# A change to a kernel

A Trainium2 kernel in raw Bass. Each change is traced through the code before it is run; then its result is given, and at the end why.

## The inputs

From the reference program:

~~~python
D_MODEL = 1024
BATCH = 1
SEQ = 256
DEPTH = 1
HEAD_DIM = 64
RWKV_HEADS = 12
RWKV_WIDTH = RWKV_HEADS * HEAD_DIM
DECAY_LORA = 64
ICLR_LORA = 64
GATE_LORA = 128
ATTN_GROUPS = ((128, 1), (512, 4), (2048, 16))
HEADS_PER_GROUP = 4
ATTN_HEADS = HEADS_PER_GROUP * len(ATTN_GROUPS)
ATTN_WIDTH = ATTN_HEADS * HEAD_DIM
ATTN_OUT_WIDTH = HEADS_PER_GROUP * HEAD_DIM
ATTN_BLOCK = 128
ROPE_THETA = 10000.0
D_FF = -(-8 * D_MODEL // (3 * 256)) * 256
SHIFT_WIDTH = 3 * RWKV_WIDTH + DECAY_LORA + ICLR_LORA + GATE_LORA
IN_WIDTH = SHIFT_WIDTH + 3 * ATTN_WIDTH + 2 * D_MODEL
NORM_EPS = 1e-6
GN_EPS = 64e-5
DEPTH_2 = 2
HEAD_DIM_2 = D_MODEL // 16
NSA_HEADS = 8
NSA_KV_GROUPS = 2
FOX_HEADS = 4
MOBA_HEADS = 4
MIX_WIDTH = (NSA_HEADS + FOX_HEADS + MOBA_HEADS) * HEAD_DIM_2
ROPE_DIM = HEAD_DIM_2 // 4
ROPE_THETA_2 = 500000.0
CMP_LEN = 32
CMP_STRIDE = 16
CMP_HIDDEN = 4 * HEAD_DIM_2
SLC_LEN = 64
SLC_TOPN = 8
WIN = 512
MOBA_BLOCK = 256
MOBA_TOPK = 3
QBLOCK = 128
def setup_inputs(seed=0):
    out = dict(first_inputs(seed))
    for name, value in second_inputs(seed + 1).items():
        if name != "x":
            out[name + "_2"] = value
    return out
def setup_inputs(seed=0):
    import zlib
    import numpy as np
    out = dict(_drawn_inputs(seed))
    spreads = {}
    factors = {'g_post_mix': 3.297,
     'w2': 8.0,
     'k_k': 3.583,
     'k_a': 2.856,
     'lnx_w': 4.956,
     'lnx_b': 8.0,
     'g_pre_ffn': 2.757,
     'g_post_ffn': 4.017,
     'norm_g_2': 3.259,
     'b_ada_2': 5.547,
     'fox_fbias_2': 64.0,
     'cmp_pos_2': 6.478}
    for name, (base, spread) in spreads.items():
        noise = np.random.default_rng([zlib.crc32(name.encode()), seed]).standard_normal(out[name].shape)
        drawn = base * np.exp(spread * noise) if base else spread * noise
        out[name] = __import__('jax').numpy.asarray(drawn.astype(out[name].dtype))
    for name, factor in factors.items():
        out[name] = (out[name] * factor).astype(out[name].dtype)
    return out
~~~

## The kernel

This version passes the check below. Parts that the changes do not touch are left out, as marked.

~~~python
import math
from contextlib import ExitStack
import numpy as np
import concourse.bass as bass
from concourse import mybir
F32 = mybir.dt.float32
F32R = mybir.dt.float32r
I32 = mybir.dt.int32
ACT = mybir.ActivationFunctionType
ALU = mybir.AluOpType
AX = mybir.AxisListType
P = 128
D = 1024
S = 256
NT = S // P
# ... lines 16 to 18 left out
LAYERS = 2
HD = 64
SCALE = HD ** -0.5
RW = 768
# ... lines 23 to 27 left out
SLOT = 4096
SHIFT_TILES = 20
C = 64
# ... lines 31 to 36 left out
EARLY_WIDTHS = (("lora", 2 * RW), ("dilated", 3 * 384), ("score_mask", 5 * C),
                ("level1_t", C), ("levels_t", len(LEVELS) * C))
# ... lines 39 to 50 left out
CONST_AT, CONST_N = columns(CONST_WIDTHS)
EARLY_AT, EARLY_N = columns(EARLY_WIDTHS)
PARAM_AT, PARAM_N = columns(PARAM_WIDTHS)
# ... lines 54 to 56 left out
def constants():
    a, early = np.zeros((P, CONST_N), np.float32), np.zeros((P, EARLY_N - 2 * RW), np.float32)
    def put(name, value):
        at, w = CONST_AT[name] if name in CONST_AT else EARLY_AT[name]
        if name in EARLY_AT:
            early[:, at - 2 * RW:at - 2 * RW + w] = np.asarray(value, np.float32).reshape(P, w)
            return
        a[:, at:at + w] = np.asarray(value, np.float32).reshape(P, w)
# ... lines 65 to 78 left out
    put("ident_stack", (row % 64) == np.arange(64)[None, :])
# ... lines 80 to 89 left out
    put("dilated", np.concatenate(dil, 1))
    r, c = i[:, None] % C, np.arange(C)[None, :]
# ... lines 92 to 94 left out
    put("score_mask", np.concatenate([strict, incl, strict, incl, -1.0 * level(1, r, c)], 1))
    put("level1_t", -1.0 * level(1, c, r))
    put("levels_t", np.concatenate([level(b, c, r) for b in LEVELS], 1))
# ... lines 98 to 105 left out
    put("cmp_add", np.concatenate([np.where(m, 0, NEG) for m in cmp_ok], 1))
    put("cmp_keep", np.concatenate(cmp_ok, 1))
# ... lines 108 to 110 left out
def cols(v):
    return np.asarray(v).reshape(-1, P).T
def k_tiles(w):
    kdim, n = w.shape
    return np.ascontiguousarray(np.asarray(w).reshape(kdim // P, P, n).transpose(1, 0, 2).reshape(P, -1))
def chunked(w, width=512):
    return np.stack([k_tiles(w[:, j:j + width]) for j in range(0, w.shape[1], width)])
def rows_chunked(w):
    k, n = w.shape
    return np.ascontiguousarray(w.T.reshape(n // 512, 4, P, k).transpose(0, 2, 1, 3).reshape(n // 512, P, 4 * k))
def layout(inp):
    g = {k: np.asarray(v) for k, v in inp.items()}
    params = np.concatenate([
# ... lines 124 to 126 left out
        cols(g["a0"][0]), cols(g["k_k"][0]), cols(g["k_a"][0]), cols(g["r_k"][0].reshape(-1)),
        cols(g["lnx_w"][0]), cols(g["lnx_b"][0]),
    ], axis=1)
    assert params.shape == (P, PARAM_N)
    layers = np.stack([np.concatenate([
        cols(g["b_ada_2"][l]), cols(g["norm_g_2"][l].reshape(-1)), np.broadcast_to(g["fox_fbias_2"][l][None], (P, 4)),
        g["cmp_pos_2"][l].reshape(2, 16, 2, HD).transpose(2, 3, 0, 1).reshape(P, 32),
        k_tiles(g["cmp_w2_2"][l, 0]), k_tiles(g["cmp_w2_2"][l, 1])], 1) for l in (*range(LAYERS), LAYERS - 1)])
    const, early = constants()
# ... lines 136 to 138 left out
    first = np.concatenate([shift, q, k, v[:, :512]], 1)
    in2 = []
    for l in range(LAYERS):
        w = g["w_in_2"][l]
        nq = w[:, :512].reshape(D, 2, 4, HD).transpose(0, 2, 1, 3).reshape(D, 512)
        part = lambda a, b: w[:, a:b]
        chunks = [
            np.concatenate([part(512, 640), part(640, 768), part(768, 896), part(1024, 1152)], 1),
# ... lines 147 to 149 left out
            np.concatenate([part(896, 1024), part(1152, 1280), part(1816, 2072)], 1),
            np.concatenate([part(2588, 2844), part(1280, 1304), part(2072, 2076)], 1),
        ]
        in2.append(np.concatenate([k_tiles(c) for c in chunks], 1))
    w_out2 = g["w_out_2"].copy()
    w_out2[:, :512] = g["w_out_2"][:, :512].reshape(LAYERS, 2, 4, HD, D).transpose(0, 2, 1, 3, 4).reshape(LAYERS, 512, D)
    up = [g["w_ffn_in"][0]] + [g["ffn_w13_2"][l, f] for l in range(LAYERS) for f in range(2)]
    down = [g["w_ffn_out"][0]] + [g["ffn_w2_2"][l, f] for l in range(LAYERS) for f in range(2)]
    up = [w.reshape(D, 2, FC, 256).transpose(2, 0, 1, 3).reshape(FC, KD, P, 512).transpose(0, 2, 1, 3).reshape(FC, P, SLOT) for w in up]
    down = [w.reshape(FC, 2, P, D).transpose(0, 2, 1, 3).reshape(FC, P, 2 * D) for w in down]
    return {
        "const": const, "params": params, "layers": layers,
# ... lines 162 to 168 stand in the diff
        "in2": np.stack(in2),
        "cmp1": np.stack([k_tiles(g["cmp_w1_2"][l, i]) for l in range(LAYERS) for i in range(2)]),
        "w_out2": np.concatenate([chunked(w_out2[l]) for l in range(LAYERS)]),
    }
ADA1_CHUNKS, ADA2_CHUNKS = 12, 18
# ... lines 174 to 180 stand in the diff
MIX2_CHUNKS = 7
IN2_ORDER = (0, 4, 5, 1, 2, 3)
# ... lines 183 to 185 left out
        self.engine, self.sem, self.base, self.n = engine, sem, 0, 0
# ... lines 187 to 195 left out
def build(nc, T, out):
    with ExitStack() as ctx:
        def sb(name, shape, dt=F32):
            return ctx.enter_context(nc.sbuf_tensor(name, shape, dt))
        def sem(name):
            return ctx.enter_context(nc.semaphore(name))
        const = sb("const", [P, CONST_N])
        params = sb("params", [P, PARAM_N])
        x = sb("x_res", [P, NT, D])
        xn = sb("xn", [P, NT, D])
        hT = sb("hT", [P, KD, S])
        ring = sb("ring", [P, 2, SLOT])
        ring_down = sb("ring_down", [P, 2, 2 * D])
# ... lines 209 to 212 left out
        row = sb("row", [P, D])
        mod = sb("mod", [P, 72])
        mod_sums = sb("mod_raw", [P, 3 * 72 + 4])
        mod_raw, mod_raw_layers = mod_sums[:, 0:216].rearrange("p (l n) -> p l n", l=3), mod_sums[:, 72:220]
        mod_scale = sb("mod_scale", [P, 3, KD])
# ... lines 218 to 221 left out
        raw = sb("raw", [P, 3, S + 2])
# ... lines 223 to 226 left out
        c2_row = sb("c2_row", [P, D])
        sums = sb("ada_sums", [P, 2, 4])
        ARENA = 24064
        with nc.sbuf_tensor("split", [P, 18432], F32R) as split:
            pass
        arena = sb("arena", [P, ARENA])
# ... lines 233 to 239 left out
        lora = early[:, 0:2 * RW]
        def K(name, a=0, b=None):
            if name in EARLY_AT:
                at, w = EARLY_AT[name]
                return early[:, at + a:at + (w if b is None else b)]
            at, w = CONST_AT[name]
            return const[:, at + a:at + (w if b is None else b)]
        def PR(name, a=0, b=None):
            at, w = PARAM_AT[name]
            return params[:, at + a:at + (w if b is None else b)]
# ... lines 250 to 252 left out
        def places(start, *widths):
            out = []
            for w in widths:
                out.append(arena[:, start:start + w])
# ... lines 257 to 264 left out
        v1 = v1.rearrange("p (t n) -> p t n", t=NT)
# ... lines 266 to 271 left out
        inv_ns = [a.rearrange("p (m n) -> p m n", m=8) for a in (inv_n, raw[:].rearrange("p a n -> p (a n)")[:, 0:512])]
# ... lines 273 to 276 left out
        norm_kk = arena[:, Z2 + 4608:Z2 + 6144]
        dev, sq = places(Z2 + 6656, 1536, 1536)
        sig, merged = arena[:, Z2:Z2 + 4096], arena[:, Z2 + 4096:Z2 + 6144]
        ytmp = arena[:, Z2 + 6144:Z2 + 6656].rearrange("p (b n) -> p b n", b=2)
# ... lines 281 to 283 left out
        decays = [a.rearrange("p (w c n) -> p w c n", w=2, c=4) for a in (scratch[:, 512:512 + 520], early[:, EARLY_N:EARLY_N + 520])]
# ... lines 285 to 289 left out
        trans = pre_flat[:, 384:640].rearrange("p (w c n) -> p w c n", w=2, c=2)
        krs = [[a.rearrange("p (h k n) -> p h k n", h=2, k=2) for a in pair]
# ... lines 292 to 297 stand in the diff
        (cm2, v2, gh, ghrep, kcmp, vblk, csm, cpt, f_pos, f_neg, g2sig, ftmp, cst, gt) = places(
            0, 4096, 1592, 64, 256, 16, 512, 256, 256, 256, 256, 48, 48, 64, P)
        o2 = arena[:, 12288:14336]
        pb, pt = places(14336, 6 * 384, 4 * 384)
        zb, lf8 = places(18432, 1024, 256)
        v2 = v2.rearrange("p (t n) -> p t n", t=NT)
# ... lines 304 to 307 left out
        lf8 = lf8.rearrange("p (t n) -> p t n", t=2)
        pb = pb.rearrange("p (b n) -> p b n", b=6)
        pt = pt.rearrange("p (b n) -> p b n", b=4)
# ... lines 311 to 320 stand in the diff
        down_done = sem("down_done")
        half_done = sem("half_done")
# ... lines 323 to 339 left out
        mod_ready = sem("mod_ready")
# ... lines 341 to 344 left out
        ht_full = sem("ht_full")
# ... lines 346 to 357 left out
        fsd_ready = sem("fsd_ready")
        y_ready = sem("y_ready")
# ... lines 360 to 366 stand in the diff
        ym_read = sem("ym_read")
        ym_ready = sem("ym_ready")
# ... lines 369 to 382 left out
        kn_full = sem("kn_full")
        kn_clamped = sem("kn_clamped")
# ... lines 385 to 391 stand in the diff
        dve_prep = sem("dve_prep")
        tr_full = sem("tr_full")
# ... lines 394 to 400 stand in the diff
        p_full = sem("p_full")
        xy_ready = sem("xy_ready")
# ... lines 403 to 450 left out
        t_full = sem("t_full")
# ... lines 452 to 458 stand in the diff
            return 16 * (g // 2 + 1) + 8 * more
# ... lines 460 to 500 left out
        def _(sp):
            sp.dma_start(params[:], T["params"]).then_inc(s_params, 16)
            released = [None, None]
            def load(g, src, release):
                if released[0]:
                    wait(sp, *released[0])
                n = src.shape[-1]
                sp.dma_start(ring[:, g % 2, 0:n], src).then_inc(slot_full[g % 2], 16)
                released[:] = [released[1], release]
            def ffn_split(g, f, done=None):
                up, dn = 2 * FC * f, FC * f
                def step(c, i=0):
                    sp.wait_ge(up_low, up + 2 * (c - 1) + 2 * i)
                    sp.dma_start(ring[:, (g + c) % 2], T["up"][FC * f + c + i]).then_inc(slot_full[(g + c) % 2], 16)
                    sp.wait_ge(dn_low, dn + c - 1 + i)
                    sp.dma_start(ring_down[:, c % 2], T["down"][FC * f + c + i]).then_inc(down_full[c % 2], 16)
                    if f < ADA_FFNS:
# ... lines 518 to 524 stand in the diff
                if done is not None:
                    sp.wait_ge(bank_full, done)
                for c in range(2):
                    sp.dma_start(ring_down[:, c], T["down"][FC * f + c]).then_inc(down_full[c], 16)
                with sp.Fori(0, FC - 3, 2) as i:
                    step(2, i)
                    step(3, i)
# ... lines 532 to 552 stand in the diff
            for c in range(4):
                load(g + c, T["gates1"][c], (cm_full, 32 + 4 * (c + 1)))
                if c == 1:
                    sp.wait_ge(gn_var, 1)
                    sp.dma_start(pos_i, T["pos"].broadcast_to([P, S])).then_inc(s_lora, 16)
                    sp.dma_start(now[:], T["layers"][0]).then_inc(s_layers, 16)
            load(g + 4, T["w_b"], (ym_full, 8))
            sp.wait_ge(pass_done, PAIRS // 2)
            sp.dma_start(side, T["w_out"][1]).then_inc(side_loaded, 16)
            for c in range(2):
                load(g + 5 + c, T["w_a"][c], (ym_full, 8 + 4 * (c + 1)))
            load(g + 7, T["w_out"][0], (bank_full, 3))
            ffn_split(G_FFN1, 0, DONE_MIX1 + 4)
            for l in range(LAYERS):
# ... lines 567 to 569 left out
                for c, part in enumerate(IN2_ORDER):
                    a, w = IN2_AT[part], 8 * IN2_WIDTHS[part]
                    used = (cm_full, 48 + 16 * l + 4 * (part + 1)) if part < 4 else (tm_full, 4 + 4 * l + 2 * (part - 3))
                    load(g + c, T["in2"][l, :, a:a + w], used)
                    if c == 1:
                        sp.wait_ge(down_done, FC * (2 + 2 * l))
                        sp.dma_start(side, T["cmp1"][2 * l + 1]).then_inc(side_loaded, 16)
                        sp.wait_ge(apart_used, 32 + 4 * ADA_PER_FFN * (2 * l + 2))
                        sp.dma_start(cmp_side, T["cmp1"][2 * l]).then_inc(cmp_loaded, 16)
                sp.wait_ge(cmp_full, l + 1)
                sp.dma_start(side, T["w_out2"][2 * l + 1]).then_inc(side_loaded, 16)
                load(g + 6, T["w_out2"][2 * l], (bank_full, DONE_MIX2 + PER_LAYER_DONE * l + 3))
                sp.wait_ge(o_ready, 8 * (l + 1))
                sp.dma_start(now[:], T["layers"][l + 1]).then_inc(s_layers, 16)
                ffn_split(g + MIX2_CHUNKS, 2 + 2 * l, DONE_MIX2 + PER_LAYER_DONE * l + 4)
            sp.wait_ge(s_layers, 16 * (LAYERS + 1))
            for t in range(NT):
                sp.wait_ge(y_ready, t + 1)
                sp.dma_start(out[:, t], xn[:, t]).then_inc(s_out, 16)
            sp.wait_ge(s_out, 16 * NT)
        @block.tensor
        def _(pe):
            mm = pe.matmul
            def chunk(g, more=0):
                pe.wait_ge(slot_full[g % 2], full_count(g, more))
# ... lines 595 to 601 left out
            def gate_row(n, column, part=range(KD)):
                if part[0] == 0:
                    wait(pe, fin_read, 4 * n)
                for k in part:
                    last = mm(bank[2 + k // 4][:, (k % 4) * P:(k % 4 + 1) * P], column[:, k:k + 1].broadcast_to([P, P]), ident,
# ... lines 607 to 609 left out
            def hand_over(n, column, mods, behind_ffn):
                pe.wait_ge(mod_ready, mods)
# ... lines 612 to 621 left out
            def ffn_split(f, n):
# ... lines 623 to 660 left out
                def down(c, i=0):
# ... lines 662 to 664 left out
                    for t in range(NT):
                        for h in range(2):
                            for k in range(2):
                                a, w = slice(k * S + t * P, k * S + t * P + P), slice(k * D + h * 512, k * D + h * 512 + 512)
# ... lines 669 to 693 left out
            def rotate(table, base, rbase, j):
# ... lines 695 to 699 left out
                mm(bank[6 + r % 2][:, 0:S], K(kind), raw[:, q % 3, 1:S + 1], start=True, stop=True).then_inc(rope_full, 1)
# ... lines 701 to 761 left out
            def rwkv():
                pe.wait_ge(lr_in, 1)
                pe.wait_ge(s1_o, 4)
                pe.wait_ge(s_lora, 16)
# ... lines 766 to 932 left out
            def mixer2(l):
# ... lines 934 to 985 left out
                mm(bank[2][:, P:S], lf8[:, 1], K("tri"), start=False, stop=True, skip_group_check=True).then_inc(f_full, 1)
# ... lines 987 to 1073 left out
            pe.wait_ge(s_const, 16)
# ... lines 1075 to 1101 left out
        def _(act):
# ... lines 1103 to 1106 left out
            def high_up(f, g, c, h, i=0):
                if h == 0:
                    act.wait_ge(slot_full[(g + c) % 2], full_count(g + c, i))
                wait(act, half_done, 2 * FC * f + 2 * (c - 1) + h + 1 + 2 * i if c else 0)
                F(up_hi[:, h], ring[:, (g + c) % 2, h * 2048:(h + 1) * 2048], ACT.Copy).then_inc(up_high, 1)
# ... lines 1112 to 1137 left out
            def norm(n, sub, mods=None, rows=True, split_of=None):
                f(stat[:, 30:31], K("ones", 0, 1), ACT.Sqrt)
                for t in range(NT):
                    for j in (2 * t, 2 * t + 1):
                        if n == 0:
                            act.wait_ge(s_x, 16)
# ... lines 1144 to 1149 left out
                    f(stat[:, 4 + t:5 + t], stat[:, 21 + 2 * t:22 + 2 * t], ACT.Sqrt, bias=stat[:, 2 + t:3 + t], scale=1.0 / D).then_inc(sd_ready, 1)
# ... lines 1151 to 1153 left out
                act.wait_ge(mod_ready, mods)
# ... lines 1155 to 1159 left out
                for t in range(NT):
# ... lines 1161 to 1163 left out
                if split_of is not None:
                    high_up(*split_of, 0, 1)
                    for t in range(NT):
# ... lines 1167 to 1169 left out
            def channel_major(table, base, qbase, part=range(64)):
                for j, (kind, q, _, dest) in enumerate(table):
# ... lines 1172 to 1174 left out
                    if q is not None:
                        wait(act, cm_out, since(qbase, q - 2))
                        dest = raw[:, q % 3, 1:S + 1]
# ... lines 1178 to 1181 left out
            def rms_of_output(n, done, downs=None):
                f(stat[:, 31:32], K("ones", 0, 1), ACT.Sqrt)
                for t in range(NT):
# ... lines 1185 to 1192 left out
                    f(stat[:, 14 + t:15 + t], stat[:, 9 + 2 * t:10 + 2 * t], ACT.Sqrt, bias=stat[:, 12 + t:13 + t], scale=1.0 / D).then_inc(fsd_ready, 1)
# ... lines 1194 to 1208 left out
            def rwkv():
# ... lines 1210 to 1212 left out
                for w in range(PAIRS):
# ... lines 1214 to 1216 left out
                    f(sgw[:, c], b0[:, 0:S], ACT.Sigmoid, bias=PR("w0", w, w + 1))
                    f(iclr[:, c], b1[:, 0:S], ACT.Sigmoid, bias=PR("a0", w, w + 1))
# ... lines 1219 to 1225 stand in the diff
                def turned(ps, n):
                    act.wait_ge(tr_full, 4 * ps + n + 1)
# ... lines 1228 to 1236 left out
                for ps in range(PAIRS // 2):
# ... lines 1238 to 1260 left out
                    f(ymix[:, ps * 512:(ps + 1) * 512].rearrange("p (w r n) -> p r w n", r=2, n=C),
                      psum[:, 2:4, 0:S].rearrange("p r (w n) -> p r w n", n=C), ACT.Copy).then_inc(pass_done, 1)
                act.wait_ge(gn_ms, 1)
                f(sq, sq, ACT.Sqrt).then_inc(gn_sd, 1)
            def mixer2(l):
                base, qbase, U = CM_2 + 16 * l, Q1 + Q2 * l, NP * l
                channel_major(T2, base, qbase, range(0, 4))
                for i, (c0, c1) in enumerate(((0, 512), (512, 796))):
                    for t in range(NT):
# ... lines 1270 to 1303 left out
                            f(o2[:, pair * S:(pair + 1) * S], bank[O_BANK[pair % 2]][:, 0:S], ACT.Copy).then_inc(o_ready, 1)
            act.wait_ge(s_c, 16)
# ... lines 1306 to 1318 stand in the diff
            to_row(0)
            channel_major(TG, CM_G, 0)
# ... lines 1321 to 1329 left out
            for l in range(LAYERS):
# ... lines 1331 to 1338 left out
                ffn_split(2 + 2 * l, G_B, G_LAYER + PER_LAYER * (l + 1) if l < LAYERS - 1 else None)
            norm(8, 0, rows=False)
        @block.vector
        def _(dve):
# ... lines 1343 to 1345 left out
            def angles():
# ... lines 1347 to 1349 left out
                dve.wait_ge(s_lora, 32)
# ... lines 1351 to 1353 left out
                v(ts(ang, posf, K("inv_freq2"), None, ALU.mult))
# ... lines 1355 to 1370 left out
                    v.settle()
                dve.nop().then_inc(ang_ready, 1)
# ... lines 1373 to 1381 stand in the diff
                dve.wait_ge(apart_full[j % 4], 16 * (j // 4 + 1))
                dot(ada_tile[:, j % 4], c_row, mod_raw[:, 0, 4 * FIRST + j:4 * FIRST + j + 1]).then_inc(apart_used, 1)
            def ada_layers(f, c, i=0):
                m = ADA_PER_FFN * f + c - 1
                for q in range(4):
                    dve.wait_ge(apart_full[q], 128 + 16 * (m + 1) + 16 * i)
                    dot(ada_slot[:, q], c2_row[:], sums[:, c % 2, q:q + 1]).then_inc(apart_used, 1)
                dve.wait_ge(apart_used, 32 + 4 * (m + 1) + 4 * i)
                dve.tensor_copy(mod_raw_layers[:, bass.ds(4 * m + 4 * i, 4)], sums[:, c % 2]).then_inc(sums_kept, 1)
            def low_up(f, g, c, h, i=0):
                dve.wait_ge(up_high, 2 * FC * f + 2 * c + h + 1 + 2 * i)
                tt(up_lo[:, h], ring[:, (g + c) % 2, h * 2048:(h + 1) * 2048], up_hi[:, h].bitcast(F32), ALU.subtract).then_inc(up_low, 1)
# ... lines 1394 to 1427 left out
            def mean_square(n, t):
                dve.wait_ge(ss_ready, 4 * n + 2 * t + 1)
                ts(stat[:, 2 + t:3 + t], stat[:, 20 + 2 * t:21 + 2 * t], 1.0 / D, EPS, ALU.mult, ALU.add).then_inc(ms_ready, 1)
            def normed(n, t):
                dve.wait_ge(sd_ready, 2 * n + t + 1)
                v(dve.reciprocal(stat[:, 6 + t:7 + t], stat[:, 4 + t:5 + t]))
                v.settle()
                for c in ((slice(0, 512), slice(512, D)) if t else (slice(0, D),)):
                    ts(xn[:, t, c], x[:, t, c], stat[:, 6 + t:7 + t], None, ALU.mult).then_inc(xn_ready, 1)
            def modulate(n, sub, split):
# ... lines 1438 to 1442 left out
                for t in range(NT):
# ... lines 1444 to 1446 left out
                if split:
                    modulated(hT, 0)
                    v(modulated(hT, 1))
                    for t in range(NT):
# ... lines 1451 to 1453 left out
            def quarter(n, j, done, rms, downs=None):
# ... lines 1455 to 1466 left out
                if j % 2:
                    dve.wait_ge(fin_read, 4 * n + j + 1)
                    dve.wait_ge(x_ready, 4 * n + j)
                    dst = x[:, j // 2, 512:D]
                    tt(dst, dst, fin[:, 1], ALU.add).then_inc(x_ready, 1)
            def output_rms(n, t):
                dve.wait_ge(fss_ready, 4 * n + 2 * t + 1)
                ts(stat[:, 12 + t:13 + t], stat[:, 8 + 2 * t:9 + 2 * t], 1.0 / D, EPS, ALU.mult, ALU.add).then_inc(fms_ready, 1)
# ... lines 1475 to 1477 left out
            def hand_over(n, done, rms, sub, split, downs=None):
# ... lines 1479 to 1486 left out
                mean_square(n + 1, 0)
                if downs is None:
                    normed(n + 1, 0)
                quarter(n, 3, done, rms, downs)
                if downs is not None:
                    normed(n + 1, 0)
                mean_square(n + 1, 1)
                if sub is None:
                    return
                normed(n + 1, 1)
# ... lines 1497 to 1510 left out
            def channel_major(table, base, qbase, rbase, part=range(64)):
                for j, (kind, q, r, dest) in enumerate(table):
                    if j not in part:
                        continue
                    if kind == "shift":
                        dve.wait_ge(cm_pre, q + 1)
                        stt(dest, pre[:, q % 3], PR("mu", j, j + 1), raw[:, q % 3, 1:S + 1], ALU.mult, ALU.add).then_inc(cm_out, 1)
# ... lines 1518 to 1556 left out
            def rwkv():
# ... lines 1558 to 1571 left out
                def scaled(ps, lp):
                    w, kr, decay = 2 * ps + lp, krs[ps % 2][lp], decays[ps % 2]
                    dve.wait_ge(e_ready, w + 1)
                    v(tt(kr[:, :, 1].rearrange("p h (c n) -> p h c n", c=2), col(r_t, w).rearrange("p (h c n) -> p h c n", h=2, c=2),
                         decay[:, lp, :, 1:C + 1].rearrange("p (h c) n -> p h c n", h=2), ALU.mult))
                    v.settle()
                    v(tt(kt[:, lp], kbuf[:, lp], decay_inv[:, lp], ALU.mult))
                def products(ps, lp):
                    w, decay = 2 * ps + lp, decays[ps % 2]
                    v(stt(cs[:, lp], col(r_t, w), PR("r_k", w, w + 1), kbuf[:, lp], ALU.mult, ALU.mult))
                    v.settle()
                    tt(by_chunk(kbuf[:, lp]), by_chunk(kt[:, lp]), decay[:, lp, :, C:C + 1].broadcast_to([P, 4, C]), ALU.mult).then_inc(dve_prep, 1)
                def masked(ps, n):
# ... lines 1585 to 1587 left out
                    v(tt(scores[:, pair].rearrange("p e k n -> p e (k n)"), psum[:, 4:6, 0:5 * C], K("score_mask").unsqueeze(1).broadcast_to([P, 2, 5 * C]),
# ... lines 1589 to 1592 left out
                    tt(xys[ps % 2][:, lp, 0, 2 * h:2 * h + 2], scores[:, pair, 4], K("ident_stack").unsqueeze(1).broadcast_to([P, 2, C]),
# ... lines 1594 to 1607 left out
                for ps in range(PAIRS // 2):
# ... lines 1609 to 1634 left out
                    decay = decays[ps % 2]
                    dve.wait_ge(zt_full, ps + 1)
                    v(dve.tensor_copy(state[:, :, 0], bank[0][:, 0:128].rearrange("p (w n) -> p w n", w=2)))
                    for step, b, t in ((0, bank[1], 128), (1, bank[0], 256)):
                        for lp in range(2):
                            last = stt(trans[:, lp, step], K("ident_stack"), decay[:, lp, step + 1, C:C + 1], b[:, t + lp * HD:t + (lp + 1) * HD],
# ... lines 1641 to 1674 left out
            def mod_first(l):
                dve.wait_ge(sums_kept, ADA_PER_FFN * (2 * l + 1))
                dve.wait_ge(s_layers, 16 * (l + 1))
                v(tt(mod[:, 0:24], mod_raw[:, l + 1, 0:24], NOW("b_ada", 0, 24), ALU.add))
                v.settle()
                v(stt(mod_scale[:, 0], mod3[:, 0, 1], 1.0, NOW("norm_g", 0, KD), ALU.add, ALU.mult))
                ts(mod_gate[:, 0], mod3[:, 0, 2], 0.5, None, ALU.mult).then_inc(mod_ready, 1)
                dve.wait_ge(mod_ready, 3 + 2 * l)
            def mod_rest(l):
                dve.wait_ge(sums_kept, ADA_PER_FFN * (2 * l + 2))
                v(tt(mod[:, 24:72], mod_raw[:, l + 1, 24:72], NOW("b_ada", 24, 72), ALU.add))
# ... lines 1686 to 1688 left out
                dve.tensor_copy(mod_gate[:, 1], mod3[:, 1, 2]).then_inc(mod_ready, 1)
                dve.wait_ge(mod_ready, 4 + 2 * l)
            def mixer2(l):
                base, qbase, rbase, U = CM_2 + 16 * l, Q1 + Q2 * l, R1 + R2 * l, NP * l
# ... lines 1693 to 1699 stand in the diff
                        for g in range(2):
                            z = cm2[h, i * S:(i + 1) * S] if g == par else bank[i][h, 0:S]
                            pos = NOW("cmp_pos", 16 * i, 16 * i + 16)[h]
                            for jh in range(2):
                                zz = z.rearrange("p (r j q) -> p j r q", j=8, q=2)[:, :, jh:jh + 15, par]
                                last = tt(zb[h, i, 8 * jh:8 * jh + 8, g, 0:15], zz, pos[:, 8 * jh:8 * jh + 8].unsqueeze(2).broadcast_to([HD, 8, 15]), ALU.add)
# ... lines 1706 to 1710 left out
                v(tt(xf, v2[:, :, 792:796], NOW("fox_bias").unsqueeze(1).broadcast_to([P, 2, 4]), ALU.add))
# ... lines 1712 to 1716 left out
                dve.wait_ge(gate_exp, l + 1)
                v(ts(g2sig, g2sig, 1.0, None, ALU.add))
# ... lines 1719 to 1725 stand in the diff
                    if rep == 0:
                        v(last)
# ... lines 1728 to 1730 left out
                for h in range(2):
                    last = dve.tensor_copy(ghrep[:, h].rearrange("p (g r c) -> p g r c", g=2, r=4),
                                           bank[3][:, P + 64 + 32 * h:P + 96 + 32 * h].rearrange("p (g c) -> p g c", g=2).unsqueeze(2).broadcast_to([P, 2, 4, 16]))
# ... lines 1734 to 1739 left out
                tt(vblk, bank[3][:, 64:128].unsqueeze(1).broadcast_to([P, 8, HD]), K("cmp_block").unsqueeze(2).broadcast_to([P, 8, HD]),
# ... lines 1741 to 1747 left out
                for e in range(2):
                    v(tt(csm4[:, :, 4 * e:4 * e + 4], bank[e][:, 0:128].rearrange("p (t h c) -> p t h c", t=2, h=4),
                         K("cmp_add").rearrange("p (t c) -> p t c", t=2).unsqueeze(2).broadcast_to([P, 2, 4, 16]), ALU.add))
# ... lines 1751 to 1754 left out
                tt(csm3, csm3, cst[:, 0:16].unsqueeze(2).broadcast_to([P, 16, 16]), ALU.subtract).then_inc(cs_sub, 1)
                dve.wait_ge(cs_exp, l + 1)
                v(tt(csm4, csm4, K("cmp_keep").rearrange("p (t c) -> p t c", t=2).unsqueeze(2).broadcast_to([P, 2, 8, 16]), ALU.mult))
# ... lines 1758 to 1766 left out
                tt(csm3, csm3, cst[:, 48:64].unsqueeze(2).broadcast_to([P, 16, 16]), ALU.mult).then_inc(cs_prob, 1)
                channel_major(T2, base, qbase, rbase, range(12, 16))
                for i in range(NP + 2):
                    if i < NP:
# ... lines 1771 to 1774 left out
                        for e in range(2):
                            b = bank[S_BANK[i % 2][e]]
                            v(masked_max(pb[:, (2 * i + e) % 6, 0:P], b[:, 0:P], K("causal", P, S), mx[:, c + 2 * e:c + 2 * e + 1]))
                            v(masked_max(pb[:, (2 * i + e) % 6, P:384], b[:, P:384], K("causal"), mx[:, c + 2 * e + 1:c + 2 * e + 2]))
# ... lines 1779 to 1794 left out
                        wait(dve, pv_full, behind(U, p - 1))
                        dve.tensor_copy(pt[:, (2 * p) % 4], bank[T_BANK[0]][:, 0:384]).then_inc(t_ready[0], 1)
# ... lines 1797 to 1811 stand in the diff
            v(tt(mod[:, 16:48], mod_raw[:, 0, 16:48], PR("b_ada1", 16, 48), ALU.add))
            v.settle()
            v(stt(mod_scale[:, 1], mod3[:, 1, 1], 1.0, PR("g_norm", KD, 2 * KD), ALU.add, ALU.mult))
            tt(mod_gate[:, 0:2], mod3[:, 0:2, 2], PR("g_post").rearrange("p (s k) -> p s k", s=2), ALU.mult).then_inc(mod_ready, 1)
# ... lines 1816 to 1824 left out
            for l in range(LAYERS):
# ... lines 1826 to 1832 left out
                if l < LAYERS - 1:
# ... lines 1834 to 1839 left out
            for t in range(NT):
# ... lines 1841 to 1845 left out
        def _(pool):
            g = Steps(pool, pool_step)
            tt, ts = pool.tensor_tensor, pool.tensor_scalar
            def channel_major(table, base, qbase):
                for j, (kind, q, _, _) in enumerate(table):
# ... lines 1851 to 1854 left out
                    if kind == "shift":
                        tt(pre[:, q % 3], raw[:, q % 3, 0:S], raw[:, q % 3, 1:S + 1], ALU.subtract).then_inc(cm_pre, 1)
                    else:
                        if kind == "rope2":
                            pool.wait_ge(trig_ready, 1)
                        cos = K("cos1") if kind == "rope1" else cos2[:]
                        tt(pre[:, q % 3], raw[:, q % 3, 1:S + 1], cos, ALU.mult).then_inc(cm_pre, 1)
# ... lines 1862 to 1867 left out
            def add(n):
                for t in range(NT):
# ... lines 1870 to 1878 left out
            def rwkv():
                col = lambda a, w: a[:, w * S:(w + 1) * S]
# ... lines 1881 to 1887 stand in the diff
                    g(tt(bbuf[:, lp], col(kk, w), col(iclr, w), ALU.mult))
                def scaled(ps, lp):
                    w, kr, decay = 2 * ps + lp, krs[ps % 2][lp], decays[ps % 2]
                    pool.wait_ge(e_ready, w + 1)
                    g(tt(kr[:, :, 0].rearrange("p h (c n) -> p h c n", c=2), col(kk, w).rearrange("p (h c n) -> p h c n", h=2, c=2),
                         decay[:, lp, :, 0:C].rearrange("p (h c) n -> p h c n", h=2), ALU.mult))
                    g.settle()
                    g(tt(bt[:, lp], bbuf[:, lp], decay_inv[:, lp], ALU.mult))
                def carried(ps, lp):
                    decay = decays[ps % 2]
                    g.settle()
                    tt(by_chunk(bbuf[:, lp]), by_chunk(bt[:, lp]), decay[:, lp, :, C:C + 1].broadcast_to([P, 4, C]), ALU.mult).then_inc(pool_prep, 1)
                def first_y(ps, n):
                    y = xys[ps % 2][:, n // 2, 1, 2 * (n % 2):2 * (n % 2) + 2]
# ... lines 1902 to 1908 stand in the diff
                    tt(inv_ns[n % 2][:, four], scores_of[ps % 2][:, four, 0], K("levels_t", j * C, (j + 1) * C).unsqueeze(1).broadcast_to([P, 4, C]),
                       ALU.mult).then_inc(nl_ready, 1)
# ... lines 1911 to 1941 left out
                        first(ps + 1)
                pool.wait_ge(gn_dev, 1)
# ... lines 1944 to 1951 stand in the diff
            rwkv()
            for j in range(8):
                pool.wait_ge(ym_read, 9 + j)
                tt(merged[:, j * S:(j + 1) * S], merged[:, j * S:(j + 1) * S], ytmp[:, j % 2], ALU.add).then_inc(ym_ready, 1)
# ... lines 1956 to 1962 stand in the diff
                for p in range(NP):
                    pool.wait_ge(r_scale, NP * l + p + 1)
                    c = 4 * (p % 3)
                    for e in range(2):
                        for q, (a, b) in enumerate(((0, P), (P, 384))):
                            part, s = pb[:, (2 * p + e) % 6, a:b], c + 2 * e + q
                            last = tt(part, part, ri[:, s:s + 1].broadcast_to([P, b - a]), ALU.mult)
# ... lines 1970 to 1972 left out
def program(nc, arrays):
    T = {n: nc.dram_tensor(f"in_{n}", a.shape, mybir.dt.from_np(a.dtype), kind="ExternalInput").ap() for n, a in arrays.items()}
    out = nc.dram_tensor("out_0", (P, NT, D), F32, kind="ExternalOutput").ap()
    build(nc, T, out)
def kernel(**inputs):
# ... lines 1978 to 1980 left out
    arrays = {n: np.ascontiguousarray(a) for n, a in layout(inputs).items()}
    program(nc, arrays)
    r = run_bass_kernel_spmd(nc, [{f"in_{n}": a for n, a in arrays.items()}], core_ids=[0])
    return r.results[0]["out_0"].reshape(P, NT, D).transpose(1, 0, 2).reshape(1, NT * P, D)
~~~

## The check

Each version is built for the chip and then run in the instruction-level simulator with its race detector on. The run must end, and the outputs must be finite and agree with the reference within bounds. A version can fail by a data race, a semaphore race, a deadlock, NaN or inf, wrong values, a read of memory that it has not written, or a refusal by the build. The simulator fills memory that was never written with NaN and refuses most reads of bytes that still belong to an earlier tile.

## Change 1, to the kernel above

~~~diff
--- before.py
+++ after.py
@@ -162,7 +162,8 @@
         "early": np.concatenate([np.concatenate([g["w2"][0], g["a2"][0]], 0), g["g2"][0], early], 1),
         "x": g["x"][0].reshape(NT, P, D).transpose(1, 0, 2).reshape(P, NT * D),
         "pos": g["positions_2"], "c": g["c"], "c_2": g["c_2"],
-        "ada": np.concatenate([rows_chunked(g["w_ada"][0])] + [rows_chunked(g["w_ada_2"][l]) for l in range(LAYERS)]),
+        "ada_head": np.ascontiguousarray(rows_chunked(g["w_ada"][0])[:FIRST].transpose(1, 0, 2).reshape(P, FIRST * 4 * D)),
+        "ada": np.concatenate([rows_chunked(g["w_ada"][0])[FIRST:]] + [rows_chunked(g["w_ada_2"][l]) for l in range(LAYERS)]),
         "in1": chunked(first), "in1_v": k_tiles(v[:, 512:]), "gates1": chunked(np.concatenate([ga, gb], 1)),
         "w_a": chunked(g["w_a"][0]), "w_b": k_tiles(g["w_b"][0]), "w_out": chunked(g["w_out"][0]),
         "up": np.concatenate(up), "down": np.concatenate(down),
@@ -174,7 +175,8 @@
 FIRST = 4
 ADA_FFNS = 4
 ADA_PER_FFN = FC - 2
-G_MIX1 = FIRST
+G_MIX1 = 0
+HEAD = (0, 2, 5, 8, 11, 14, 16)
 G_GATES = G_MIX1 + 10
 G_FFN1 = G_GATES + 8
 G_LAYER = G_FFN1 + FC
@@ -292,6 +294,7 @@
                for pair in ((kr0[:, 0:512], kr0[:, 512:1024]), (xn_flat[:, 1536:2048], rot_flat))]
         ada_tile = arena[:, 18304:22400].rearrange("p (b n) -> p b n", b=4)
         c_row = arena[:, 22400:23424]
+        ada_head = arena[:, 0:16 * D].rearrange("p (b n) -> p b n", b=16)
         ada_slot = arena[:, 19712:23808].rearrange("p (b n) -> p b n", b=4)
         posf, ang, turns, pos_i = places(20000, S, S, S, S)
         pos_i = pos_i.bitcast(I32)
@@ -311,10 +314,11 @@
         g2sig = g2sig.rearrange("p (t n) -> p t n", t=2)
         cmp_side = arena[:, 19712:23808]
         ident = K("ident")
-        s_params, s_const, s_x, s_lora, s_layers, s_c, s_c2 = (sem(n + "_loaded") for n in ("params", "const", "x", "lora", "layers", "c", "c2"))
+        s_params, s_const, s_x, s_lora, s_layers, s_c = (sem(n + "_loaded") for n in ("params", "const", "x", "lora", "layers", "c"))
         slot_full = [sem("slot0_full"), sem("slot1_full")]
         down_full = [sem("down0_full"), sem("down1_full")]
         ada_used = sem("ada_used")
+        head_full = [sem(f"head{b}_full") for b in range(len(HEAD) - 1)]
         apart_full = [sem(f"apart{b}_full") for b in range(4)]
         apart_used = sem("apart_used")
         sums_kept = sem("sums_kept")
@@ -360,7 +364,7 @@
         s_out = sem("s_out")
         dve_step = sem("dve_step")
         pool_step = sem("pool_step")
-        raw_zero = sem("raw_zero")
+        pool_zero = sem("pool_zero")
         ang_ready = sem("ang_ready")
         trig_ready = sem("trig_ready")
         ym_full = sem("ym_full")
@@ -385,7 +389,6 @@
         kn_sqrt = sem("kn_sqrt")
         kn_rec = sem("kn_rec")
         kk_ready = sem("kk_ready")
-        bd_zero = sem("bd_zero")
         cs_ready = sem("cs_ready")
         e_ready = sem("e_ready")
         pool_prep = sem("pool_prep")
@@ -394,7 +397,6 @@
         tr_ready = sem("tr_ready")
         sc_full = sem("sc_full")
         sc_ready = sem("sc_ready")
-        y0_ready = sem("y0_ready")
         nl_ready = sem("nl_ready")
         w_full = sem("w_full")
         w_ready = sem("w_ready")
@@ -452,7 +454,6 @@
         t_ready = [sem("t_ready_even"), sem("t_ready_odd")]
         pv_full = sem("pv_full")
         o_ready = sem("o_ready")
-        pool_zb = sem("pool_zb")
         def up_slot(g):
             return ring[:, g % 2, :]
         def full_count(g, more=0):
@@ -518,7 +519,7 @@
                         m = ADA_PER_FFN * f + c - 2
                         for q in range(4):
                             sp.wait_ge(apart_used, 32 + 4 * (m - 1) + q + 1 + 4 * i)
-                            sp.dma_start(ada_slot[:, q], T["ada"][ADA1_CHUNKS + m + i, :, q * D:(q + 1) * D]).then_inc(apart_full[q], 16)
+                            sp.dma_start(ada_slot[:, q], T["ada"][ADA1_CHUNKS - FIRST + m + i, :, q * D:(q + 1) * D]).then_inc(apart_full[q], 16)
                 for c in range(2):
                     load(g + c, T["up"][FC * f + c], (up_low, up + 2 * (c + 1)))
                 wait(sp, down_done, FC * f)
@@ -532,21 +533,20 @@
                 step(FC - 1)
                 released[:] = [(up_low, up + 2 * (FC - 1)), (up_low, up + 2 * FC)]
             sp.dma_start(c_row, T["c"].broadcast_to([P, D])).then_inc(s_c, 16)
-            load(0, T["ada"][0], (ada_used, 1))
-            load(1, T["ada"][1], (ada_used, 2))
-            sp.dma_start(x[:], T["x"].rearrange("p (t n) -> p t n", t=NT)).then_inc(s_x, 16)
-            sp.dma_start(const[:], T["const"]).then_inc(s_const, 16)
-            load(2, T["ada"][2], (ada_used, 3))
-            load(3, T["ada"][3], (ada_used, 4))
+            for b in range(len(HEAD) - 1):
+                sp.dma_start(ada_head[:, HEAD[b]:HEAD[b + 1]].rearrange("p b n -> p (b n)"), T["ada_head"][:, HEAD[b] * D:HEAD[b + 1] * D]).then_inc(head_full[b], 16)
+                if b == 1:
+                    sp.dma_start(x[:], T["x"].rearrange("p (t n) -> p t n", t=NT)).then_inc(s_x, 16)
+                    sp.dma_start(const[:], T["const"]).then_inc(s_const, 16)
             g = G_MIX1
             for c in range(8):
                 load(g + c, T["in1"][c], (cm_full, 4 * (c + 1)))
                 for s in range(4):
                     wait(sp, apart_used, 4 * c + s - 3)
-                    sp.dma_start(ada_tile[:, s], T["ada"][FIRST + c, :, s * D:(s + 1) * D]).then_inc(apart_full[s], 16)
+                    sp.dma_start(ada_tile[:, s], T["ada"][c, :, s * D:(s + 1) * D]).then_inc(apart_full[s], 16)
                 if c == 2:
                     sp.dma_start(early[:, 0:EARLY_N], T["early"]).then_inc(s_lora, 16)
-                    sp.dma_start(c2_row[:], T["c_2"].broadcast_to([P, D])).then_inc(s_c2, 16)
+                    sp.dma_start(c2_row[:], T["c_2"].broadcast_to([P, D])).then_inc(s_c, 16)
             load(g + 8, T["in1"][8], (tm_full, 2))
             load(g + 9, T["in1_v"], (tm_full, 4))
             g = G_GATES
@@ -1219,7 +1219,7 @@
                     f(gate1[:, c], b0[:, S:2 * S], ACT.Copy).then_inc(lr_ready, 1)
                 def decays_of(ps, lp):
                     act.wait_ge(cs_ready, 2 * ps + lp + 1)
-                    act.wait_ge(bd_zero, 1)
+                    act.wait_ge(pool_zero, 2)
                     c4 = cs[:, lp].rearrange("p (c n) -> p c n", c=4)
                     f(decays[ps % 2][:, lp, :, 1:C + 1], c4, ACT.Exp, scale=-DECAY)
                     f(decay_inv[:, lp], cs[:, lp], ACT.Exp, scale=DECAY).then_inc(e_ready, 1)
@@ -1306,13 +1306,13 @@
             f(c_row, c_row, ACT.Silu).then_inc(c_ready, 1)
             act.wait_ge(s_const, 16)
             norm(0, 0, 1)
-            act.wait_ge(raw_zero, 1)
+            act.wait_ge(pool_zero, 1)
             channel_major(T1, 0, 0)
             for i in range(4):
                 act.wait_ge(tm_full, i + 1)
                 a, b = ((0, 512), (512, 768))[i // 2]
                 f(v1[:, i % 2, a:b], bank[i][:, 0:b - a], ACT.Copy).then_inc(tm_ready, 1)
-            act.wait_ge(s_c2, 16)
+            act.wait_ge(s_c, 32)
             f(c2_row[:], c2_row[:], ACT.Silu).then_inc(c_ready, 1)
             attention1()
             rwkv()
@@ -1373,9 +1373,9 @@
             def dot(weights, c_of, out):
                 return dve.tensor_tensor_reduce(out=weights, in0=weights, in1=c_of, scale=1.0, scalar=0.0, op0=ALU.mult, op1=ALU.add, accum_out=out)
             def ada_first(j):
-                if j % 4 == 0:
-                    dve.wait_ge(slot_full[j // 4 % 2], full_count(j // 4))
-                last = dot(ring[:, j // 4 % 2, (j % 4) * D:(j % 4 + 1) * D], c_row, mod_raw[:, 0, j:j + 1])
+                if j in HEAD:
+                    dve.wait_ge(head_full[HEAD.index(j)], 16)
+                last = dot(ada_head[:, j], c_row, mod_raw[:, 0, j:j + 1])
                 if j % 4 == 3:
                     last.then_inc(ada_used, 1)
             def ada_beside(j):
@@ -1693,7 +1693,7 @@
                 channel_major(T2, base, qbase, rbase, range(0, 4))
                 dve.wait_ge(swap_full, l + 1)
                 dve.wait_ge(cm_evac, base + 2)
-                dve.wait_ge(pool_zb, 1)
+                dve.wait_ge(pool_zero, 3)
                 for i in range(2):
                     for par in range(2):
                         h = half(par)
@@ -1719,7 +1719,7 @@
                 v.settle()
                 v(dve.reciprocal(g2sig, g2sig))
                 dve.wait_ge(fx_ln, l + 1)
-                dve.wait_ge(pool_zb, 1)
+                dve.wait_ge(pool_zero, 3)
                 for rep in range(2):
                     last = stt(lf8[:, :, 64 * rep:64 * rep + 4], ftmp[:, 24:32].rearrange("p (t n) -> p t n", t=2), -1 / SCALE,
                                ftmp[:, 40:48].rearrange("p (t n) -> p t n", t=2), ALU.mult, ALU.add)
@@ -1797,15 +1797,16 @@
             dve.wait_ge(c_ready, 1)
             for j in range(4 * FIRST):
                 ada_first(j)
+                if j in (8, 11):
+                    mean_square(0, j == 11)
+                if j in (9, 12):
+                    normed(0, j == 12)
             dve.wait_ge(s_params, 16)
             dve.wait_ge(ada_used, FIRST)
             v(tt(mod[:, 0:16], mod_raw[:, 0, 0:16], PR("b_ada1", 0, 16), ALU.add))
             v.settle()
             stt(mod_scale[:, 0], mod3[:, 0, 1], 1.0, PR("g_norm", 0, KD), ALU.add, ALU.mult).then_inc(mod_ready, 1)
-            dve.wait_ge(s_const, 16)
-            for t in range(NT):
-                mean_square(0, t)
-                normed(0, t)
+            dve.wait_ge(mod_ready, 1)
             modulate(0, 0, False)
             channel_major(T1, 0, 0, 0)
             dve.wait_ge(apart_used, 4 * 8)
@@ -1881,7 +1882,7 @@
                 by_chunk = lambda a: a.rearrange("p (c n) -> p c n", c=4)
                 pool.wait_ge(cm_out, Q1)
                 g(pool.memset(decays[0][:, :, :, 0:1], 1.0))
-                pool.memset(decays[1][:, :, :, 0:1], 1.0).then_inc(bd_zero, 1)
+                pool.memset(decays[1][:, :, :, 0:1], 1.0).then_inc(pool_zero, 1)
                 def betas(ps, lp):
                     w = 2 * ps + lp
                     pool.wait_ge(lr_ready, w + 1)
@@ -1902,7 +1903,7 @@
                     pool.wait_ge(sc_ready, 4 * ps + n + 1)
                     g(tt(y, scores_of[ps % 2][:, 2 * n:2 * n + 2, 0], K("level1_t").unsqueeze(1).broadcast_to([P, 2, C]), ALU.mult))
                     g.settle()
-                    tt(y, y, K("ident_stack").unsqueeze(1).broadcast_to([P, 2, C]), ALU.add).then_inc(y0_ready, 1)
+                    tt(y, y, K("ident_stack").unsqueeze(1).broadcast_to([P, 2, C]), ALU.add)
                 def next_n(ps, j, lp):
                     n, four = ps * len(LEVELS) + j, slice(4 * lp, 4 * lp + 4)
                     wait(pool, w_full, 2 * n + lp - 3)
@@ -1944,8 +1945,8 @@
                 tt(sq, dev, dev, ALU.mult).then_inc(gn_sq, 1)
                 pool.wait_ge(gn_rs, 1)
                 tt(dev, dev, sq, ALU.mult).then_inc(gn_n, 1)
-            pool.memset(raw[:], 0.0).then_inc(raw_zero, 1)
-            pool.wait_ge(raw_zero, 1)
+            pool.memset(raw[:], 0.0).then_inc(pool_zero, 1)
+            pool.wait_ge(pool_zero, 1)
             pool.wait_ge(s_const, 16)
             channel_major(T1, 0, 0)
             attention1()
@@ -1956,7 +1957,7 @@
             add(0)
             add(1)
             g(pool.memset(zb, 0.0))
-            pool.memset(lf8, 0.0).then_inc(pool_zb, 1)
+            pool.memset(lf8, 0.0).then_inc(pool_zero, 1)
             for l in range(LAYERS):
                 add(2 + 3 * l)
                 channel_major(T2, CM_2 + 16 * l, Q1 + Q2 * l)
~~~

### Trace

1. Hunks in order.
- Layout: the first four ada chunks move to `ada_head` [P, 16384]; `ada` starts at chunk `FIRST`.
- `G_MIX1` goes 4 to 0; `HEAD` is new.
- `ada_head` view over arena columns 0:16384.
- Semaphores: `s_c2`, `raw_zero`, `bd_zero`, `y0_ready` and `pool_zb` go; `pool_zero` and six `head_full` come.
- SP: `ada` indices, six head loads, ring loads starting with `in1`.
- ACT: waits become `pool_zero` 2, `pool_zero` 1, `s_c` 32.
- DVE: dots read `ada_head`; norm steps for n=0 sit between dots; the `s_const` wait goes; a `mod_ready` wait comes.
- Pool: increments renamed, and the one on `first_y` dropped.

2. Layout. `rows_chunked` gives (n//512, P, 4k) with k=1024. The head is (4, P, 4096), transposed to (P, 4, 4096), reshaped to (P, 16384). Column block j is chunk j//4, quarter j%4. The old dot j read exactly that block of that chunk, and the output is still `mod_raw[:, 0, j:j+1]`. For the rest, `T["ada"][c]` with c=0..7 is old chunk 4+c, and layer chunks start at 12-4=8: `ADA1_CHUNKS - FIRST + m + i`. Old 12+m became 8+m, so the values match.

3. Head loads. b=0..5 cover blocks 0-1, 2-4, 5-7, 8-10, 11-13 and 14-15. Dots wait at j = 0, 2, 5, 8, 11, 14 on `head_full[0..5]` for 16. `HEAD` also holds 16, but j ends at 15, so index 6 is never asked for. Each semaphore has one DMA, and 16 is its full count. Both DMA sides have equal sizes, for example 2048 columns at b=0 and 3072 at b=1.

4. Does `ada_head` overlap live bytes? It ends at 16384. `ada_tile` is 18304:22400 and `c_row` is 22400:23424, both above. `xn`, `ring`, `raw` and `x` are separate tensors. Later arena writers, the evacuations of `channel_major(T1...)`, `v1` and `early` if it lies there, need the first matmuls. Those need `hT`, which DVE's `modulate` feeds after `dve.wait_ge(ada_used, FIRST)`, four increments at j=3, 7, 11, 15. The in-place product written by each dot is behind that wait. Intermediate dots rely on VectorE's strict FIFO, as did the old ring release. ACT's square outputs in `norm` are in left-out lines; whether they go to the arena is not printed.

5. Ring and counts. `load(0)` and `load(1)` now carry `in1[0]` and `in1[1]`, with no release needed on an empty ring. `load(2)` waits `cm_full` 4, the release of `load(0)`; `load(3)` waits `cm_full` 8. `full_count(0)`=16 is met by the first load of slot 0. `G_GATES`=10 and `G_FFN1`=18 keep their parity, so `g % 2` picks the same slot and every count falls by 32, matching two fewer loads per slot. The former DVE reader of `slot_full` is gone together with those loads. `early` is still behind `cm_full` 4, in c==2. `ada_tile` waits 4c+s-3: nothing for c=0, then 1 at c=1, s=0, and 29-1=28 at c=7, s=3, against 32 dots. Nothing altered there.

6. Shared `s_c`. Could the c2 DMA's partial increments meet ACT's wait for 16? That DMA is issued after `load(2)` has waited `cm_full` 4. The chain back is PE matmul, `hT`, DVE dots, `c_ready` 1, ACT Silu, ACT's `s_c` wait. So the first wait is over before the second DMA starts. The second wait, 32, needs both in full.

7. `pool_zero`. Pool increments at the raw memset and waits for 1 itself. The second increment comes at `decays[1]` after `cm_out` Q1. ACT's wait for 1 precedes its `channel_major(T1...)`, which `cm_out` depends on. The third comes after `rwkv()`, whose `e_ready` waits depend on ACT's wait for 2. DVE's waits for 3 can be met only by the `lf8` memset. Each threshold therefore has one meaning. `decays[0]` before `decays[1]` has the same pairing as before.

8. `first_y` loses `then_inc(y0_ready, 1)`. Who waited on it? No printed line waits on it, the diff removes none, and the name no longer exists, so an untouched waiter would stop the Python build. If no waiter exists, the increment carried no ordering, and readers of `y` are ordered by another count, in left-out lines. Adjacent operations keep their own `g.settle()`.

9. Interleaved norm. At j=8, `mean_square(0, False)` waits `ss_ready` 1; at j=9, `normed(0, False)` waits `sd_ready` 1; at j=11 `ss_ready` 3; at j=12 `sd_ready` 2. Can this cycle? ACT first does Silu and signals `c_ready`, then waits `s_const`, then runs `norm`, which waits `s_x` and `ms_ready`. `x` and `const` are issued after head load 1, behind no wait on DVE. ACT waits `mod_ready` 1 only after both Sqrt steps, at `act.wait_ge(mod_ready, mods)` past the t loop. DVE raises `mod_ready` after j=15. The order is acyclic.

10. A bool as t: `stat[:, 2 + t:3 + t]` gives ints, and `2 * t` gives 0 or 2. `x[:, t, c]` passes a bool as the index. A Python bool is an int, so with ordinary integer indexing True selects plane 1. A builder that tells bool apart would refuse; the printed code does not show it, leaving a small risk.

11. The removed `s_const` wait. DVE waits `ss_ready` from ACT operations issued after `act.wait_ge(s_const, 16)` and `act.wait_ge(s_x, 16)`. Both `const` and `x` are thus landed before DVE reads them. Params keep their wait of 16 before `PR`.

12. `mod_scale` into `modulate`. Formerly the later settles in `normed` lay between writer and reader; those have moved ahead. VectorE's DRAIN does not make a same-engine read-after-write safe per the Trainium skill's VectorE page, so a wait is needed: `dve.wait_ge(mod_ready, 1)` supplies it. `mod` itself is covered by `v.settle()`.

13. Semaphore number: five gone and one plus six added, net +2. The skill gives 256 on the core, of which some are reserved; the total cannot be formed.

14. Weighing. No certain fault was found. The riskiest new access is the DMA and in-place dots on arena 0:16384, closed by `dve.wait_ge(ada_used, FIRST)` ahead of `modulate`, on which every later printed writer of these columns depends. What remains is ACT's unseen square destination, the bool index, and an unseen `y0_ready` reader. The forecast is a pass.

Verdict before the run: it passes the check (chance of passing: 82 in 100).

### Result

The version passed the check. It also gave the right result on a Trainium2 chip.

## Why change 1 passed

A near version failed with a data race:

~~~text
RaceCondition: Single-core race (core 0)
READ(mod_scale) without proper synchronization with prior op WRITE(mod_scale) which is DVE instruction #41, but this READ is only synchronized with DVE instructions through #40.
Prior Instruction I-9319 : DVE TensorScalarPtr wait:S[dve_step]>=3 out=[dt.float32@mod_scale_set:[[24, 128], [1, 8]]] in=[dt.float32@mod_set+8:[[72, 128], [1, 8]], 1, dt.float32@params_set+48:[[150, 128], [1, 8]]] op0=AluOpType.add reverse0=False op1=AluOpType.mult reverse1=False apply_transpose=False is_tensor_scalar_addr=False is_scalar_tensor_tensor=True is_tensor_tensor_scan=False negate_second_output=False  update:S[mod_ready]++1
[cut]
~~~

From that version to this one:

~~~diff
--- before.py
+++ after.py
@@ -1807,4 +1807,5 @@
             v.settle()
             stt(mod_scale[:, 0], mod3[:, 0, 1], 1.0, PR("g_norm", 0, KD), ALU.add, ALU.mult).then_inc(mod_ready, 1)
+            dve.wait_ge(mod_ready, 1)
             modulate(0, 0, False)
             channel_major(T1, 0, 0, 0)
~~~

The easiest place to break was the way from the `stt` that writes `mod_scale[:, 0]` to its readers in `modulate(0, 0, False)`. Before the change, `mean_square(0, t)` and `normed(0, t)` stood between them. `normed` issues a reciprocal and then `v.settle()`, so the Vector queue waited on later Vector work before reaching `modulate`. The change moves both calls up among the dots, and no printed settle is left after the `stt`. The line `dve.wait_ge(mod_ready, 1)` restores the order, because that `stt` carries the first increment of `mod_ready`.

The near version lacks only that line. Its message names the write I-9319, Vector instruction #41, `update:S[mod_ready]++1`, and a read of `mod_scale` synchronized only through #40. The reader is cut from the message; it is likely the first operation in `modulate` on the same engine, since ACT has `act.wait_ge(mod_ready, mods)`.

The rule comes from the message, and the skill page on VectorE agrees: its DRAIN does not make a same-engine read-after-write safe.

The other new access, head loads and in-place dots in arena columns 0 to 16384, is held by six separate `head_full` semaphores and by `dve.wait_ge(ada_used, FIRST)`.

The trace in hindsight. The forecast was right. Step 12 decided it: it saw that the settles in `normed` had moved ahead of the write and named `dve.wait_ge(mod_ready, 1)` as what replaces them, which is the race of the near version. The closing step ranked the arena region as riskiest instead. Step 4 left open the destination of ACT's squares, step 8 a hidden waiter on `y0_ready`, step 13 the semaphore total; these rested on left-out lines. Step 10 left open a bool as index. The pass settles the bool, the waiter and the total; for the squares it shows no race in the simulator, and the chip gave the right result.

To carry over. When instructions with their own settles are moved out from between a Vector write and a Vector read of the same buffer, check that a wait that covers the write, or an explicit drain, still stands before the reader.
